# A change to a kernel

A Trainium2 kernel in raw Bass. Each change is traced through the code before it is run; then its result is given, and at the end why.

## The inputs

From the reference program:

~~~python
D_MODEL = 1024
BATCH = 1
SEQ = 1024
DEPTH = 2
CHUNK = 64
HEAD_DIM = 64
N_MIXERS = 2
SWA_Q_HEADS = 16
SWA_KV_HEADS = 4
SWA_WINDOW = 128
SWA_WIN_CHUNKS = SWA_WINDOW // CHUNK
FOX_HEADS = 16
FOX_QBLOCK = 128
D_FF = -(-8 * D_MODEL // (3 * 256)) * 256
ROPE_THETA = 10000.0
RMS_EPS = 1e-6
NEG_INF = -1e30
N_A_LAYERS = (DEPTH + 1) // 2
N_B_LAYERS = DEPTH // 2
kernel_name = "hybrid_swa_sink_fox_trunk"
_drawn_inputs = setup_inputs
def setup_inputs(seed: int = 0) -> dict:
    key = jax.random.key(seed)
    ks = jax.random.split(key, 16)
    f32 = jnp.float32
    D = D_MODEL
    swa_in_w = (SWA_Q_HEADS + 2 * SWA_KV_HEADS) * HEAD_DIM
    fox_in_w = 3 * FOX_HEADS * HEAD_DIM + FOX_HEADS
    x = jax.random.normal(ks[0], (BATCH, SEQ, D), f32)
    norm_mix = 1.0 + 0.05 * jax.random.normal(ks[1], (DEPTH, D), f32)
    norm_ffn = 1.0 + 0.05 * jax.random.normal(ks[2], (DEPTH, D), f32)
    swa_w_in = jax.random.normal(ks[3], (N_A_LAYERS, D, swa_in_w), f32) * D ** -0.5
    swa_sinks = jax.random.normal(ks[4], (N_A_LAYERS, SWA_Q_HEADS), f32)
    swa_w_out = jax.random.normal(ks[5], (N_A_LAYERS, SWA_Q_HEADS * HEAD_DIM, D), f32) * (SWA_Q_HEADS * HEAD_DIM) ** -0.5
    fox_w_in = jax.random.normal(ks[6], (N_B_LAYERS, D, fox_in_w), f32) * D ** -0.5
    fox_f_bias = (jnp.linspace(1.0, 6.0, FOX_HEADS, dtype=f32)[None, :]
                  + 0.1 * jax.random.normal(ks[7], (N_B_LAYERS, FOX_HEADS), f32))
    fox_w_out = jax.random.normal(ks[8], (N_B_LAYERS, FOX_HEADS * HEAD_DIM, D), f32) * (FOX_HEADS * HEAD_DIM) ** -0.5
    ffn_w_gate_up = jax.random.normal(ks[9], (DEPTH, D, 2 * D_FF), f32) * D ** -0.5
    ffn_w_down = jax.random.normal(ks[10], (DEPTH, D_FF, D), f32) * D_FF ** -0.5
    norm_final = 1.0 + 0.05 * jax.random.normal(ks[11], (D,), f32)
    return {"x": x, "norm_mix": norm_mix, "norm_ffn": norm_ffn,
            "swa_w_in": swa_w_in, "swa_sinks": swa_sinks, "swa_w_out": swa_w_out,
            "fox_w_in": fox_w_in, "fox_f_bias": fox_f_bias, "fox_w_out": fox_w_out,
            "ffn_w_gate_up": ffn_w_gate_up, "ffn_w_down": ffn_w_down,
            "norm_final": norm_final}
def setup_inputs(seed=0):
    import zlib
    import numpy as np
    out = dict(_drawn_inputs(seed))
    spreads = {}
    factors = {'swa_sinks': 8.0}
    for name, (base, spread) in spreads.items():
        noise = np.random.default_rng([zlib.crc32(name.encode()), seed]).standard_normal(out[name].shape)
        drawn = base * np.exp(spread * noise) if base else spread * noise
        out[name] = __import__('jax').numpy.asarray(drawn.astype(out[name].dtype))
    for name, factor in factors.items():
        out[name] = (out[name] * factor).astype(out[name].dtype)
    return out
~~~

## The kernel

This version passes the check below. Parts that the changes do not touch are left out, as marked.

~~~python
import numpy as np
from contextlib import ExitStack
import concourse.bass as bass
from concourse import mybir
FP32 = mybir.dt.float32
F32R = mybir.dt.float32r
BF16 = mybir.dt.bfloat16
ALU = mybir.AluOpType
ACT = mybir.ActivationFunctionType
AX = mybir.AxisListType
P = 128
SEQ = 1024
D = 1024
KD = D // P
TT = SEQ // P
HALF = SEQ // 2
HD = 64
CHUNK = 64
SWA_Q, SWA_KV = 16, 4
GQ = SWA_Q // SWA_KV
FOX_H = 16
# ... lines 22 to 24 left out
SWA_IN = (SWA_Q + 2 * SWA_KV) * HD // P
FOX_IN = 3 * FOX_H * HD // P
EPS = 1e-6
SCALE = HD ** -0.5
BIG = 1e30
def trunk(nc, x, norm_mix, norm_ffn, swa_w_in, swa_sinks, swa_w_out, fox_w_in, fox_f_bias, fox_w_out,
          w_gate_up, w_down, norm_final, rope, masks, out):
    ctx = ExitStack()
    with ctx:
        base = (nc.sbuf_base + 63) // 64 * 64
        def at(name, kib, shape, dt=FP32):
            return nc.alloc_sbuf_tensor_at(name, shape, dt, offset=base + int(kib * 1024))
        x_t = at("x_t", 0, [P, KD, SEQ])
# ... lines 38 to 41 left out
        h_hi = at("h_hi", 32, [P, KD, SEQ], F32R)
        h_lo = at("h_lo", 64, [P, KD, SEQ], F32R)
# ... lines 44 to 50 left out
        fox_first = [at("fox_first_q_hi", 112, [P, SEQ], F32R), at("fox_first_q_lo", 116, [P, SEQ], F32R),
                     at("fox_first_k", 120, [P, SEQ], F32R), at("fox_first_v_hi", 124, [P, TT, P], F32R),
# ... lines 53 to 60 stand in the diff
        hid_lo = at("hid_lo", 128, [P, 8, SEQ], F32R)
# ... lines 62 to 69 stand in the diff
        w_hi = [at(f"w_hi{i}", 168 + 4 * i, [P, KD, P], F32R) for i in range(2)]
        w_lo = [at(f"w_lo{i}", 176 + 4 * i, [P, KD, P], F32R) for i in range(2)]
        rstd = at("rstd", 184, [P, SEQ])
        ssq = at("ssq", 188, [P, SEQ])
# ... lines 74 to 79 stand in the diff
        small_at = [204 * 1024]
        def small(name, shape, dt=FP32):
# ... lines 82 to 86 left out
        ident = small("ident", [P, P])
# ... lines 88 to 90 left out
        ones = small("ones", [P, P])
        gains = small("gains", [P, 5, KD])
# ... lines 93 to 102 left out
        part_hi = [at(f"part_hi{i}", 136 + 4 * i, [P, SEQ], F32R) for i in range(2)]
        part_lo = [at(f"part_lo{i}", 144 + 4 * i, [P, SEQ], F32R) for i in range(2)]
# ... lines 105 to 108 left out
        psum = nc.alloc_psum_tensor("psum", [P, 8 * HALF], FP32)
        bank = [psum[:, i * HALF:(i + 1) * HALF] for i in range(8)]
        x_scr = nc.dram_tensor("x_scr", [P, KD, SEQ], FP32).ap()
        swa_qk = [nc.dram_tensor(f"swa_qk_{w}", [(SWA_Q + SWA_KV) * HD, SEQ], FP32).ap() for w in ("hi", "lo")]
        swa_v = [nc.dram_tensor(f"swa_v_{w}", [SWA_KV // 2, P, TT, P], FP32).ap() for w in ("hi", "lo")]
        fox_qk = [nc.dram_tensor(f"fox_qk_{w}", [2 * FOX_H * HD, SEQ], FP32).ap() for w in ("hi", "lo")]
        fox_v = [nc.dram_tensor(f"fox_v_{w}", [FOX_H // 2, P, TT, P], FP32).ap() for w in ("hi", "lo")]
        cum_scr = nc.dram_tensor("cum_scr", [FOX_H, SEQ], FP32).ap()
        def sem(name):
            return ctx.enter_context(nc.semaphore(name))
        w_loaded = [sem(f"w_loaded{i}") for i in range(2)]
        w_high = sem("w_high")
# ... lines 121 to 132 stand in the diff
        h_ready = sem("h_ready")
        hi_done = sem("hi_done")
        sq_done = sem("sq_done")
        sq_used = sem("sq_used")
        nat_done = sem("nat_done")
# ... lines 138 to 145 left out
        c_ready = sem("c_ready")
        part_high = sem("part_high")
        part_low = sem("part_low")
        value_high = sem("value_high")
        part_t = sem("part_t")
        stored = [sem(f"stored{i}") for i in range(2)]
# ... lines 152 to 161 left out
        x_stored = sem("x_stored")
# ... lines 163 to 173 left out
        def wait(eng, s, value):
            if not (isinstance(value, int) and value <= 0):
                eng.wait_ge(s, value)
# ... lines 177 to 187 left out
        class Attention:
            def __init__(self, name):
# ... lines 190 to 207 left out
                self.tiles = [(0, 1), (2, 3), (4,), (5,), (6,), (7,)] if self.fox else [(t,) for t in range(TT)]
# ... lines 209 to 215 stand in the diff
                self.unit_fills = sum(self.fills)
                self.groups = TT // 2 if self.fox else TT
# ... lines 218 to 237 left out
        O_BANK = 6
# ... lines 239 to 245 stand in the diff
                return 2 * pi + i // a.steps, i // a.steps, i % a.steps
            return None if last else (2 * pi + 2, 0, i - 2 * a.steps)
        def a_done(a, pi, i, first):
# ... lines 249 to 254 left out
        def rows(e):
            return slice(e * HD, (e + 1) * HD)
# ... lines 257 to 260 left out
        def fox_pieces(blocks, tb, p):
            at0, found = 0, []
# ... lines 263 to 271 left out
        w_in_view = {"swa": swa_w_in[0].rearrange("(k p) n -> p k n", p=P),
# ... lines 273 to 277 left out
        x_view = x[0].rearrange("(t p) d -> t p d", p=P)
        out_view = out[0].rearrange("(t p) d -> t p d", p=P)
        @block.sync
        def _(sp):
            def load_w(c, p, src, n=KD):
                wait(sp, w_split, c - 1)
                sp.dma_start(w_raw[p][:, 0:n, :], src).then_inc(w_loaded[p], 16)
            def strip(view, m):
                return view[:, :, bass.ds(m * P, P)]
# ... lines 287 to 289 left out
            def load_qk(a, u, e):
                hi, lo = a.qk
                wait(sp, a.qk_done, a.steps * (u - 1))
                if a.fox:
                    q_hi, q_lo, k = fox_operands(u, e)[:3]
                    for r in range(2):
                        sp.dma_start(q_hi[rows(r), :].bitcast(FP32), hi[bass.ds(u * HD, HD), :]).then_inc(a.qk_in[e], 16)
                        sp.dma_start(k[rows(r), :].bitcast(FP32), a.qk[r][bass.ds((FOX_H + u) * HD, HD), :])\
                            .then_inc(a.qk_in[e], 16)
                    sp.dma_start(q_lo[rows(0), :].bitcast(FP32), lo[bass.ds(u * HD, HD), :]).then_inc(a.qk_in[e], 16)
# ... lines 300 to 311 stand in the diff
                if a.fox:
                    for src, dst in zip(a.v, fox_operands(u, e)[3:]):
                        sp.dma_start(dst[:, :, :].bitcast(FP32),
                                     src[bass.ds(pi, 1)].rearrange("a p t d -> (a p) t d"))\
# ... lines 316 to 324 left out
            def load_ffn(layer, c0):
                for cg, cd, t0, n in ff_phases(c0):
# ... lines 327 to 329 left out
                    with sp.Fori(0, KD // 2) as i:
                        for p in range(2):
                            load_w(cd + 2 * i + p, p,
                                   dn_view[layer][:, t0:t0 + n, bass.ds((2 * i + p) * P, P)], n)
            def attention_loads(a):
                if a.fox:
                    sp.wait_ge(gate_stored, 16)
# ... lines 337 to 346 stand in the diff
                if not a.fox:
# ... lines 348 to 356 left out
                sp.wait_ge(a.pv_done, a.groups * a.units)
# ... lines 358 to 377 stand in the diff
                load_out_w(C_O0, w_out_view["swa"], i)
            load_ffn(0, C_F0)
            load_w(C_A1, 0, strip(w_in_view["fox"], 0))
# ... lines 381 to 383 left out
            sp.dma_start(wf_raw[:, :, :], w_in_view["fox"][:, :, f0:f0 + FOX_H]).then_inc(gate_in, 16)
            sp.dma_start(f_bias[:, :], fox_f_bias.rearrange("a h -> h a"), allow_slow_non_contiguous=True).then_inc(gate_in, 16)
# ... lines 386 to 393 left out
            for p in range(2):
# ... lines 395 to 401 stand in the diff
                pool.wait_ge(a.inv_done, n + 1)
# ... lines 403 to 408 left out
                else:
                    sc = score[sl][:, :].rearrange("p (g w) -> p g w", g=GQ)
                    nc.gpsimd.tensor_tensor(sc, sc, inv_l[sl][:, :].unsqueeze(2).to_broadcast([P, GQ, 2 * P]),
                                            ALU.mult).then_inc(a.norm_done, 1)
# ... lines 413 to 424 left out
            def sum_squares(c0, k):
                def pair(i, first):
                    for p in range(2):
                        for h in range(2):
                            n = 16 * k + 4 * i + 2 * p + h
                            pool.wait_ge(sq_done, n + 1)
                            wait(pool, sq_used, n)
                            if first and p == 0:
                                nc.gpsimd.tensor_copy(ssq[:, half(h)], sq[h][:, :]).then_inc(sq_used, 1)
                            else:
                                nc.gpsimd.tensor_tensor(ssq[:, half(h)], ssq[:, half(h)], sq[h][:, :], ALU.add)\
                                    .then_inc(sq_used, 1)
                pair(0, True)
                with pool.Fori(1, KD // 2) as i:
                    pair(i, False)
            def rope_cosine(c):
# ... lines 441 to 446 stand in the diff
                rope_cosine(c)
            attention(swa)
# ... lines 449 to 454 left out
        def _(act):
            def high(c, p):
                act.wait_ge(w_loaded[p], 8 * (c - p) + 16)
# ... lines 458 to 482 stand in the diff
                        .then_inc(stored[p], 16)
            def exps(a, u, e, s):
# ... lines 485 to 500 left out
            def probs_high(a, u, e, s):
                g = a.group(s)
                par = g % 2
                wait(act, a.pv_done, a.groups * u + g - 1)
                for j, blocks in enumerate(a.blocks[s]):
# ... lines 506 to 512 left out
                    else:
                        nc.scalar.activation(swa_p_hi[par][:, j, :], tb, ACT.Copy).then_inc(a.ph_done, 1)
# ... lines 515 to 546 left out
            def update(c0, k, store=False, final=False):
                def pair(i, ahead=True):
                    for p in range(2):
                        c = c0 + 2 * i + p
                        m = 2 * i + p
                        for h in range(2):
# ... lines 553 to 555 left out
                            xs = x_t[:, bass.ds(m, 1), half(h)]
                            dst = (x_fin if final else h_hi)[:, bass.ds(m, 1), half(h)]
# ... lines 558 to 574 left out
            def ffn(layer, c0, k):
                for gi, (cg, cd, t0, n) in enumerate(ff_phases(c0)):
                    def pair(j):
                        tile = FT * layer + t0 + j
                        for h in range(2):
                            act.wait_ge(evac_done, 2 * (cg + 2 * j) + h + 1)
# ... lines 581 to 583 left out
                        for h in range(2):
                            act.wait_ge(prod_done, 2 * tile + h + 1)
                            apart(act)
                            nc.scalar.activation(hid_hi[:, bass.ds(j, 1), half(h)], work_b[:, half(h)].unsqueeze(1),
                                                 ACT.Copy).then_inc(hid_hi_done, 1)
# ... lines 589 to 595 left out
                    else:
                        with act.Fori(0, n) as j:
                            pair(j)
                    if gi < len(FF_GROUPS) - 1:
# ... lines 600 to 605 stand in the diff
            act.dma_start(gains[:, 2:3, :], norm_mix[1:2].rearrange("a (k p) -> p a k", p=P), allow_slow_non_contiguous=True).then_inc(const_in, 16)
# ... lines 607 to 641 stand in the diff
            ffn(0, C_F0, 1)
            update(ff_phases(C_F0)[-1][1], 1, store=True)
            norm_root(2)
# ... lines 645 to 657 stand in the diff
            nc.scalar.activation(gate[5][:, :], gate[4][:, :], ACT.Ln).then_inc(gate_a, 1)
            with act.Fori(1, 4) as i:
                fox_in_pair(i, -1.0)
            act.wait_ge(gate_v, GATE_STEPS)
# ... lines 662 to 672 stand in the diff
            ffn(1, C_F1, 3)
            update(ff_phases(C_F1)[-1][1], 3, final=True)
# ... lines 675 to 679 left out
        def _(dve):
            V = nc.vector
            def low(c, p):
                dve.wait_ge(w_high, c + 1)
                V.tensor_tensor(w_lo[p][:, :, :], w_raw[p][:, :, :], w_hi[p][:, :, :].bitcast(FP32), ALU.subtract)\
                    .then_inc(w_split, 1)
# ... lines 686 to 698 left out
            def norm_diag(k):
                norm_factor(k)
                V.tensor_tensor(diag[:, :, :], ident[:, :].unsqueeze(1).to_broadcast([P, TT, P]),
                                nat_y[:, :].unsqueeze(2).to_broadcast([P, TT, P]), ALU.mult).then_inc(diag_done, 1)
# ... lines 703 to 720 left out
            def scores(a, u, e, s):
# ... lines 722 to 740 left out
                for g in range(GQ):
                    at0 = g % 2 * HALF + g // 2 * 2 * P
                    V.tensor_tensor_reduce(out=score[sl][:, g * 2 * P + w0:(g + 1) * 2 * P],
                                           in0=ps[:, at0 + w0:at0 + 2 * P],
                                           in1=band[:, :, :].rearrange("p a b -> p (a b)")[:, w0:2 * P],
                                           scale=SCALE, scalar=sinks[:, GQ * u + g:GQ * u + g + 1],
# ... lines 747 to 751 left out
            def inverse(a, u, e, s):
                n = a.count(u, s)
                sl = a.ring(e, s)
                dve.wait_ge(a.exp_done, n + 1)
                if a.fox:
                    m = len(a.tiles[s])
                    V.reciprocal(inv_l[sl][:, 0:m], psum_l[sl][:, 0:m]).then_inc(a.inv_done, 1)
                else:
                    V.tensor_tensor(psum_l[sl][:, :], psum_l[sl][:, :], sink_e[sl][:, :], ALU.add)\
                        .then_inc(a.sum_done, 1)
                    dve.wait_ge(a.sum_done, n + 1)
                    V.reciprocal(inv_l[sl][:, :], psum_l[sl][:, :]).then_inc(a.inv_done, 1)
            def probs_low(a, u, e, s):
                par = a.group(s) % 2
                for j, blocks in enumerate(a.blocks[s]):
# ... lines 767 to 774 left out
                    else:
                        V.tensor_tensor(swa_p_lo[par][:, j, :], tb, swa_p_hi[par][:, j, :].bitcast(FP32),
                                        ALU.subtract).then_inc(a.t_free, 1)
            def result_low(a, u, e, s, pi):
# ... lines 779 to 781 left out
                if a.fox:
                    at0 = (rows(e), bass.ds(pi, 1), slice(2 * P * g, 2 * P * (g + 1)))
                    V.tensor_tensor(o_lo[at0], pb[rows(e), 0:2 * P].unsqueeze(1), o_hi[at0].bitcast(FP32),
                                    ALU.subtract).then_inc(a.o_free, 1)
                else:
                    for r in range(2):
                        at0 = (rows(r), slice(2 * u, 2 * u + 2), slice(s * P, (s + 1) * P))
                        last = V.tensor_tensor(o_lo[at0],
                                               pb.rearrange("p (a b q) -> p a b q", a=2, b=2)[rows(r), :, r, :],
                                               o_hi[at0].bitcast(FP32), ALU.subtract)
                    last.then_inc(a.o_free, 1)
# ... lines 793 to 802 stand in the diff
                if last:
# ... lines 804 to 815 left out
            def update(c0, k, back=None, ahead_last=True, final=False, plain=False):
                def pair(i, ahead=True, back_sem=None):
                    if back_sem is not None:
                        dve.wait_ge(back_sem, 16)
                    for p in range(2):
                        c = c0 + 2 * i + p
                        m = 2 * i + p
                        for h in range(2):
                            dve.wait_ge(mm_done, 2 * c + h + 1)
                            xs = x_t[:, bass.ds(m, 1), half(h)]
                            V.tensor_tensor(xs, bank[2 * p + h].unsqueeze(1), xs, ALU.add).then_inc(evac_done, 1)
                        if not (plain or final):
                            for h in range(2):
                                n = 16 * k + 4 * i + 2 * p + h
                                dve.wait_ge(hi_done, n + 1)
                                xs = x_t[:, bass.ds(m, 1), half(h)]
# ... lines 832 to 847 left out
            def ffn(layer, c0, k):
                for gi, (cg, cd, t0, n) in enumerate(ff_phases(c0)):
                    def pair(j):
# ... lines 851 to 861 left out
                        for h in range(2):
                            dve.wait_ge(silu_done, 2 * tile + h + 1)
                            dve.wait_ge(evac_done, 2 * (c + 1) + h + 1)
# ... lines 865 to 878 left out
                    else:
                        with dve.Fori(0, n) as j:
                            pair(j)
# ... lines 882 to 905 stand in the diff
                if not first:
                    dve.wait_ge(c_ready, c)
                scale_half(c, 0, work_a, bank[2 * p])
# ... lines 909 to 912 left out
                dve.wait_ge(evac_done, 2 * c + 2)
# ... lines 914 to 919 left out
                V.tensor_tensor(work_b[:, :], work_b[:, :], rope_sin[:, :], ALU.mult).then_inc(sin_done, 1)
                dve.wait_ge(sin_done, c + 1)
                dve.wait_ge(cos_done, c + 1)
                if not first:
                    dve.wait_ge(part_low, c)
                V.tensor_tensor(work_c[:, :], rope_part[:, :], work_b[:, :], ALU.add).then_inc(c_ready, 1)
# ... lines 926 to 932 left out
            dve.wait_ge(c_ready, SWA_IN - 2)
# ... lines 934 to 993 left out
            for t in range(TT):
# ... lines 995 to 997 left out
                V.tensor_scalar(out_tile[t % 2][:, :], psum[:, t % 2 * D:(t % 2 + 1) * D], nat_y[:, t:t + 1], None,
                                ALU.mult).then_inc(out_ready, 1)
        @block.tensor
        def _(pe):
            T = nc.tensor
            def chunk(c, p, n, mh, ml, ready=None, after=None):
                pe.wait_ge(w_split, c + 1)
                for h in range(2):
                    wait(pe, evac_done, 2 * c + h - 3)
                    for k in range(n):
# ... lines 1008 to 1011 left out
                        last = T.matmul(bank[2 * p + h], w_lo[p][:, k, :], mh[:, k, half(h)], start=False,
                                        stop=k == n - 1)
                    last.then_inc(mm_done, 1)
# ... lines 1015 to 1025 stand in the diff
            def norm_bc(k):
                pe.wait_ge(diag_done, k_diag(k) + 1)
                for h in range(2):
                    T.matmul(bank[6 + h], ones[:, :], diag[:, 4 * h:4 * h + 4, :], start=True, stop=True)\
                        .then_inc(bc_done, 1)
            def k_diag(k):
# ... lines 1032 to 1038 stand in the diff
                        norm_bc(norm)
                chunk(c0, 0, n, mh, ml, ready, after0)
                chunk(c0 + 1, 1, n, mh, ml, None, after1)
            def values_t(c, before):
                pe.wait_ge(evac_done, 2 * c + 2)
                for h in range(2):
                    pe.wait_ge(part_low, before)
# ... lines 1046 to 1067 left out
            def h_wait(base):
                def ready(h, k):
                    pe.wait_ge(h_ready, base + 2 * k + h + 1)
                return ready
            def qk(a, u, e, s):
                n = a.count(u, s)
                at0 = s % 2 * SEQ
# ... lines 1075 to 1118 left out
            def pv(a, u, e, s, pi):
# ... lines 1120 to 1123 left out
                wait(pe, a.o_free, a.groups * u + g)
# ... lines 1125 to 1138 left out
            def pair_pe(a, pi, first, last):
                for i in range(2 * a.steps):
                    u, e, s = a_step(a, pi, i, last)
                    transposes(a, u, e, s)
                    if ahead := a_step(a, pi, i + a.ahead["qk"], last):
                        qk(a, *ahead)
                    if done := a_done(a, pi, i, first):
                        pv(a, *done)
# ... lines 1147 to 1152 stand in the diff
                    qk(a, 0, 0, s)
# ... lines 1154 to 1162 left out
            def ffn(layer, c0, h_base, k):
                for gi, (cg, cd, t0, n) in enumerate(ff_phases(c0)):
                    if gi == 0:
                        linear(cg, n, KD, h_hi, h_lo, h_wait(h_base), norm=k)
                        linear_rest(cg, n, KD, h_hi, h_lo)
                    else:
                        linear_rest(cg, n, KD, h_hi, h_lo, first=0)
                    def hid_wait(h, kk, t0=t0):
# ... lines 1171 to 1189 stand in the diff
            attention(swa)
            out_projection(swa, C_O0)
            ffn(0, C_F0, TT, 1)
            linear(C_A1, FOX_IN // 2, KD, h_hi, h_lo, h_wait(TT + 2 * KD), norm=2)
            pe.wait_ge(gate_w, 2)
            for h in range(2):
                for k in range(KD):
                    dst = bank[4 + h][0:FOX_H, :]
# ... lines 1198 to 1208 left out
            pe.wait_ge(evac_done, 2 * C_END)
            for t in range(TT):
                if t >= 2:
                    pe.wait_ge(out_ready, t - 1)
                for k in range(KD):
                    at0 = t % 2 * D + k * P
# ... lines 1215 to 1218 left out
def _constants():
# ... lines 1220 to 1228 left out
    masks = np.concatenate([np.eye(P), previous, own, causal], axis=1).astype(np.float32)
    return rope, masks
def kernel(**inputs):
# ... lines 1232 to 1234 left out
    rope, masks = _constants()
# ... lines 1236 to 1249 left out
~~~

## The check

Each version is built for the chip and then run in the instruction-level simulator with its race detector on. The run must end, and the outputs must be finite and agree with the reference within bounds. A version can fail by a data race, a semaphore race, a deadlock, NaN or inf, wrong values, a read of memory that it has not written, or a refusal by the build. The simulator fills memory that was never written with NaN and refuses most reads of bytes that still belong to an earlier tile.

## Change 1, to the kernel above

~~~diff
--- before.py
+++ after.py
@@ -53,8 +53,8 @@
                      at("fox_first_v_lo", 156, [P, TT, P], F32R)]
         swa_q_hi = [at("swa_q_hi0", 16, [P, 2, SEQ], F32R), at("swa_q_hi1", 64, [P, 2, SEQ], F32R)]
         swa_q_lo = [at("swa_q_lo0", 24, [P, 2, SEQ], F32R), at("swa_q_lo1", 72, [P, 2, SEQ], F32R)]
-        swa_k_hi = [at("swa_k_hi0", 192, [P, SEQ], F32R), at("swa_k_hi1", 80, [P, SEQ], F32R)]
-        swa_k_lo = [at("swa_k_lo0", 196, [P, SEQ], F32R), at("swa_k_lo1", 84, [P, SEQ], F32R)]
+        swa_k_hi = [at("swa_k_hi0", 152, [P, SEQ], F32R), at("swa_k_hi1", 80, [P, SEQ], F32R)]
+        swa_k_lo = [at("swa_k_lo0", 156, [P, SEQ], F32R), at("swa_k_lo1", 84, [P, SEQ], F32R)]
         o_hi = at("o_hi", 96, [P, KD, SEQ], F32R)
         o_lo = at("o_lo", 128, [P, KD, SEQ], F32R)
         hid_hi = at("hid_hi", 96, [P, 8, SEQ], F32R)
@@ -62,8 +62,8 @@
         rope_cos = at("rope_cos", 96, [P, SEQ])
         rope_sin = at("rope_sin", 100, [P, SEQ])
         rope_part = at("rope_part", 116, [P, SEQ])
-        start_sq = at("start_sq", 104, [P, KD, P])
-        start_x = [at(f"start_x{i}", 108 + 4 * i, [P, D]) for i in range(2)]
+        start_sq = [at(f"start_sq{i}", 104 + 12 * i, [P, KD, P]) for i in range(2)]
+        start_x = [at(f"start_x{i}", (108, 112, 120, 124)[i], [P, D]) for i in range(4)]
         gate = [at(f"gate{i}", 96 + 4 * i, [FOX_H, SEQ]) for i in range(8)]
         out_tile = [at(f"out_tile{i}", 96 + 4 * i, [P, D]) for i in range(2)]
         w_raw = [at(f"w_raw{i}", 160 + 4 * i, [P, KD, P]) for i in range(2)]
@@ -74,6 +74,7 @@
         work_a = at("work_a", 192, [P, SEQ])
         work_b = at("work_b", 196, [P, SEQ])
         work_c = at("work_c", 200, [P, SEQ])
+        start_h = [at(f"start_h{i}", 196 + 4 * i, [P, KD, P]) for i in range(2)]
         diag = at("diag", 196, [P, TT, P])
         sq = [at(f"sq{i}", 192 + 2 * i, [P, HALF]) for i in range(2)]
         cum_all = [at(f"cum_all{i}", 192 + 4 * i, [P, SEQ]) for i in range(2)]
@@ -121,12 +122,16 @@
         w_split = sem("w_split")
         mm_done = sem("mm_done")
         evac_done = sem("evac_done")
+        ident_in = sem("ident_in")
+        gain_in = sem("gain_in")
+        ones_ready = sem("ones_ready")
         const_in = sem("const_in")
         rope_in = sem("rope_in")
         const_ready = sem("const_ready")
-        xin_loaded = [sem(f"xin_loaded{i}") for i in range(2)]
+        xin_loaded = [sem(f"xin_loaded{i}") for i in range(4)]
         xin_t = sem("xin_t")
         start_copy = sem("start_copy")
+        start_square = sem("start_square")
         start_gain = sem("start_gain")
         start_hi = sem("start_hi")
         start_sum = sem("start_sum")
@@ -209,7 +214,7 @@
                 self.steps = len(self.tiles)
                 self.rings = 6 if self.fox else 4
                 self.ahead = dict(qk=4, scores=4, exps=3, inverse=3, norm=3) if self.fox else \
-                    dict(qk=3, scores=3, exps=2, inverse=2, norm=2)
+                    dict(qk=3, scores=3, exps=2, inverse=1, norm=1)
                 self.blocks = [[[(0, 0, 1), (1, 0, 2)]], [[(2, 0, 3)], [(3, 0, 4)]]] + \
                     [[[(t, 0, 4)], [(t, 4, t - 3)]] for t in range(4, TT)] if self.fox else [[0, 1]] * TT
                 self.fills = [len(b) for b in self.blocks]
@@ -239,7 +244,7 @@
         swa, fox = Attention("swa"), Attention("fox")
         cum_in = [sem(f"fox_cum_in{e}") for e in range(2)]
         swa_row = sem("swa_row")
-        N_CONST = 9
+        N_CONST = 7
         GATE_STEPS = 14
         def a_step(a, pi, i, last):
             if i < 2 * a.steps:
@@ -300,12 +305,17 @@
                     wait(sp, a.max_done, a.steps * (u - 1))
                     sp.dma_start(cum_all[e][:, :], cum_scr[bass.ds(u, 1), :].to_broadcast([P, SEQ])).then_inc(cum_in[e], 16)
                     return
-                for src, q_dst, k_dst in ((hi, swa_q_hi, swa_k_hi), (lo, swa_q_lo, swa_k_lo)):
-                    sp.dma_start(q_dst[e][:, :, :].bitcast(FP32),
+                load_q(a, u, e)
+                load_k(a, u, e)
+            def load_q(a, u, e):
+                for src, dst in zip(a.qk, (swa_q_hi, swa_q_lo)):
+                    sp.dma_start(dst[e][:, :, :].bitcast(FP32),
                                  src[2 * u * P:(2 * u + 2) * P, :].rearrange("(a p) n -> p a n", p=P))\
                         .then_inc(a.qk_in[e], 16)
+            def load_k(a, u, e):
+                for src, dst in zip(a.qk, (swa_k_hi, swa_k_lo)):
                     for r in range(2):
-                        sp.dma_start(k_dst[e][rows(r), :].bitcast(FP32),
+                        sp.dma_start(dst[e][rows(r), :].bitcast(FP32),
                                      src[(SWA_Q + u) * HD:(SWA_Q + u + 1) * HD, :]).then_inc(a.qk_in[e], 16)
             def load_v(a, u, e, pi):
                 wait(sp, a.pv_done, a.groups * (u - 1))
@@ -337,10 +347,8 @@
                     sp.wait_ge(stored[0], 16 * SWA_IN + 32 * (FOX_H + 2) // 2)
                     load_unit(a, 0, 0, 0)
                 else:
-                    for p in range(2):
-                        sp.wait_ge(stored[p], 16 * (SWA_IN - 2))
-                    sp.wait_ge(x_stored, 16)
-                    load_qk(a, 0, 0)
+                    sp.wait_ge(stored[0], 16 * (SWA_Q // 2 + 2))
+                    load_k(a, 0, 0)
                 sp.wait_ge(mm_done, 2 * (C_O1 if a.fox else C_O0))
                 for p in range(2):
                     sp.wait_ge(stored[p], 16 * (SWA_IN + (FOX_IN if a.fox else 0)))
@@ -358,20 +366,24 @@
                 k = 2 if a.fox else 0
                 sp.dma_start(x_t[:, 0:2, :], x_scr[:, 0:2, :]).then_inc(x_back[k], 16)
                 sp.dma_start(x_t[:, 2:KD, :], x_scr[:, 2:KD, :]).then_inc(x_back[k + 1], 16)
-            sp.dma_start(ident[:, :], masks[:, 0:P]).then_inc(const_in, 16)
-            sp.dma_start(start_x[0][:, :], x_view[0]).then_inc(xin_loaded[0], 16)
-            sp.dma_start(gains[:, 0:1, :], norm_mix[0:1].rearrange("a (k p) -> p a k", p=P), allow_slow_non_contiguous=True).then_inc(const_in, 16)
-            sp.dma_start(start_x[1][:, :], x_view[1]).then_inc(xin_loaded[1], 16)
-            load_w(0, 0, strip(w_in_view["swa"], 0))
-            load_w(1, 1, strip(w_in_view["swa"], 1))
-            for t in range(2, TT):
-                sp.wait_ge(xin_t, t - 1)
-                sp.dma_start(start_x[t % 2][:, :], x_view[t]).then_inc(xin_loaded[t % 2], 16)
+            sp.dma_start(ident[:, :], masks[:, 0:P]).then_inc(ident_in, 16)
+            for t in range(TT):
+                if t >= 4:
+                    sp.wait_ge(xin_t, t - 3)
+                sp.dma_start(start_x[t % 4][:, :], x_view[t]).then_inc(xin_loaded[t % 4], 16)
+                if t == 4:
+                    load_w(0, 0, strip(w_in_view["swa"], 0))
+                if t == 6:
+                    load_w(1, 1, strip(w_in_view["swa"], 1))
             sp.dma_start(rope_cos[:, :], rope[0]).then_inc(rope_in, 16)
             sp.dma_start(rope_sin[:, :], rope[1]).then_inc(rope_in, 16)
             with sp.Fori(1, SWA_IN // 2) as i:
                 for p in range(2):
                     load_w(2 * i + p, p, strip(w_in_view["swa"], 2 * i + p))
+            sp.wait_ge(x_stored, 16)
+            for p in range(2):
+                sp.wait_ge(stored[p], 32)
+            load_q(swa, 0, 0)
             load_out_w(C_O0, w_out_view["swa"], 0)
             attention_loads(swa)
             with sp.Fori(1, KD // 2) as i:
@@ -395,7 +407,7 @@
                 sp.wait_ge(out_stored[p], 16 * TT // 2)
         @block.gpsimd
         def _(pool):
-            nc.gpsimd.memset(ones[:, :], 1.0).then_inc(const_ready, 1)
+            nc.gpsimd.memset(ones[:, :], 1.0).then_inc(ones_ready, 1)
             def norm_probs(a, u, e, s):
                 n = a.count(u, s)
                 sl = a.ring(e, s)
@@ -441,6 +453,11 @@
                 pool.wait_ge(evac_done, 2 * c + 2)
                 wait(pool, c_ready, c)
                 nc.gpsimd.tensor_tensor(rope_part[:, :], work_a[:, :], rope_cos[:, :], ALU.mult).then_inc(cos_done, 1)
+            for t in range(TT):
+                pool.wait_ge(start_copy, t + 1)
+                wait(pool, start_sum, t - 1)
+                xs = x_t[:, :, t * P:(t + 1) * P]
+                nc.gpsimd.tensor_tensor(start_sq[t % 2][:, :, :], xs, xs, ALU.mult).then_inc(start_square, 1)
             pool.wait_ge(rope_in, 32)
             rope_cosine(0)
             with pool.Fori(1, SWA_IN - 2) as c:
@@ -458,25 +475,30 @@
                 wait(act, mm_done, 2 * c - 2)
                 nc.scalar.activation(w_hi[p][:, :, :], w_raw[p][:, :, :], ACT.Copy).then_inc(w_high, 1)
             def norm_root(k):
-                act.wait_ge(nat_done, k + 1)
+                if k:
+                    act.wait_ge(nat_done, k)
+                else:
+                    act.wait_ge(start_sum, TT)
                 nc.scalar.activation(nat_y[:, :], bank[5][:, 0:TT], ACT.Sqrt, bias=eps_c[:, :], scale=1.0 / D)\
                     .then_inc(sd_done, 1)
             def norm_spread(k):
                 for h in range(2):
                     act.wait_ge(bc_done, 2 * k + h + 1)
                     nc.scalar.activation(rstd[:, half(h)], bank[6 + h], ACT.Copy).then_inc(rstd_ready, 1)
-            def part_high_out(m, p, before, scale, s, value, dst, row):
+            def part_high_of(p, before, scale, s, value):
                 act.wait_ge(s, value)
                 wait(act, stored[p], 16 * (before - p))
                 nc.scalar.activation(part_hi[p][:, :], work_c[:, :], ACT.Copy, scale=scale).then_inc(part_high, 1)
-                act.wait_ge(part_low, before + 1)
-                for t, d in ((part_hi, dst[0]), (part_lo, dst[1])):
-                    act.dma_start(d[bass.ds(row * P, P), :], t[p][:, :].bitcast(FP32)).then_inc(stored[p], 16)
-            def value_high_out(m, p, before, t_before, dst):
+            def value_high_of(p, before, t_before):
                 act.wait_ge(stored[p], 16 * (before - p))
                 for h in range(2):
                     act.wait_ge(part_t, 2 * t_before + h + 1)
                     nc.scalar.activation(part_hi[p][:, half(h)], bank[4 + h], ACT.Copy).then_inc(value_high, 1)
+            def store_part(p, before, dst, m):
+                act.wait_ge(part_low, before + 1)
+                for t, d in ((part_hi, dst[0]), (part_lo, dst[1])):
+                    act.dma_start(d[bass.ds(m * P, P), :], t[p][:, :].bitcast(FP32)).then_inc(stored[p], 16)
+            def store_value(p, before, dst, m):
                 act.wait_ge(part_low, before + 1)
                 for t, d in ((part_hi, dst[0]), (part_lo, dst[1])):
                     act.dma_start(d[bass.ds(m, 1)].rearrange("a p t d -> (a p) (t d)"), t[p][:, :].bitcast(FP32))\
@@ -600,6 +622,7 @@
                         with act.Fori(0, KD // 2) as i:
                             for p in range(2):
                                 high(cd + 2 * i + p + 2, p)
+            act.dma_start(gains[:, 0:1, :], norm_mix[0:1].rearrange("a (k p) -> p a k", p=P), allow_slow_non_contiguous=True).then_inc(gain_in, 16)
             act.dma_start(band[:, :, :], masks[:, P:3 * P].rearrange("p (a b) -> p a b", a=2)).then_inc(const_in, 16)
             act.dma_start(causal[:, :], masks[:, 3 * P:4 * P]).then_inc(const_in, 16)
             act.dma_start(gains[:, 1:2, :], norm_ffn[0:1].rearrange("a (k p) -> p a k", p=P), allow_slow_non_contiguous=True).then_inc(const_in, 16)
@@ -607,35 +630,41 @@
             act.dma_start(gains[:, 3:4, :], norm_ffn[1:2].rearrange("a (k p) -> p a k", p=P), allow_slow_non_contiguous=True).then_inc(const_in, 16)
             act.dma_start(gains[:, 4:5, :], norm_final.rearrange("(a k p) -> p a k", a=1, p=P), allow_slow_non_contiguous=True).then_inc(const_in, 16)
             act.dma_start(sinks[:, :], swa_sinks.to_broadcast([P, SWA_Q])).then_inc(const_in, 16)
+            def start_high(t):
+                act.wait_ge(start_gain, t + 1)
+                nc.scalar.activation(h_hi[:, :, t * P:(t + 1) * P], start_h[t % 2][:, :, :], ACT.Copy)\
+                    .then_inc(start_hi, 1)
             for t in range(TT):
                 ps = psum[:, t % 2 * D:(t % 2 + 1) * D].rearrange("p (k q) -> p k q", q=P)
                 act.wait_ge(xin_t, t + 1)
                 nc.scalar.activation(x_t[:, :, t * P:(t + 1) * P], ps, ACT.Copy).then_inc(start_copy, 1)
-                act.wait_ge(start_copy, 2 * t + 1)
-                wait(act, start_sum, t)
-                nc.scalar.activation(start_sq[:, :, :], x_t[:, :, t * P:(t + 1) * P], ACT.Square)\
-                    .then_inc(start_copy, 1)
-                act.wait_ge(start_gain, t + 1)
-                nc.scalar.activation(h_hi[:, :, t * P:(t + 1) * P],
-                                     work_c[:, :].rearrange("p (k q) -> p k q", q=P), ACT.Copy).then_inc(start_hi, 1)
+                if t > 0:
+                    start_high(t - 1)
             high(0, 0)
+            start_high(TT - 1)
             high(1, 1)
-            act.wait_ge(start_copy, 2 * TT)
+            act.wait_ge(start_copy, TT)
             act.dma_start(x_scr[:, :, :], x_t[:, :, :]).then_inc(x_stored, 16)
             norm_root(0)
             norm_spread(0)
-            def swa_rope_pair(i, scale):
+            def swa_rope_pair(i, scale, first=False):
                 for p in range(2):
                     c = 2 * i + p
                     high(c + 2, p)
-                    part_high_out(c, p, c, scale, c_ready, c + 1, swa_qk, c)
-            swa_rope_pair(0, -1.0)
+                    if not (first and p == 0):
+                        store_part(1 - p, c - 1, swa_qk, c - 1)
+                    part_high_of(p, c, scale, c_ready, c + 1)
+            swa_rope_pair(0, -1.0, True)
             with act.Fori(1, 4) as i:
                 swa_rope_pair(i, -1.0)
             swa_rope_pair(4, 1.0)
-            for p in range(2):
-                high(12 + p, p)
-                value_high_out(p, p, 10 + p, p, swa_v)
+            high(12, 0)
+            store_part(1, 9, swa_qk, 9)
+            value_high_of(0, 10, 0)
+            high(13, 1)
+            store_value(0, 10, swa_v, 0)
+            value_high_of(1, 11, 1)
+            store_value(1, 11, swa_v, 1)
             act.wait_ge(x_stored, 16)
             attention(swa)
             update(C_O0, 0)
@@ -645,13 +674,15 @@
             norm_spread(2)
             act.wait_ge(gate_in, 32)
             nc.scalar.activation(wf_hi[:, :, :], wf_raw[:, :, :], ACT.Copy).then_inc(gate_w, 1)
-            def fox_in_pair(i, scale):
+            def fox_in_pair(i, scale, first=False):
                 for p in range(2):
                     m = 2 * i + p
                     c = C_A1 + m
                     high(c + 2, p)
-                    part_high_out(m, p, SWA_IN + m, scale, evac_done, 2 * c + 2, fox_qk, m)
-            fox_in_pair(0, -1.0)
+                    if not (first and p == 0):
+                        store_part(1 - p, SWA_IN + m - 1, fox_qk, m - 1)
+                    part_high_of(p, SWA_IN + m, scale, evac_done, 2 * c + 2)
+            fox_in_pair(0, -1.0, True)
             act.wait_ge(gate_v, 4)
             nc.scalar.activation(gate[3][:, :], gate[2][:, :], ACT.Exp).then_inc(gate_a, 1)
             act.wait_ge(gate_v, 5)
@@ -662,11 +693,19 @@
             act.dma_start(cum_scr[:, :], gate[7][:, :]).then_inc(gate_stored, 16)
             with act.Fori(4, 8) as i:
                 fox_in_pair(i, 1.0)
-            with act.Fori(0, 4) as i:
+            def value_pair(i, first=False):
                 for p in range(2):
                     m = 2 * i + p
                     high(C_A1 + 16 + m + 2, p)
-                    value_high_out(m, p, SWA_IN + 16 + m, 2 + m, fox_v)
+                    if first and p == 0:
+                        store_part(1, SWA_IN + 15, fox_qk, 15)
+                    else:
+                        store_value(1 - p, SWA_IN + 16 + m - 1, fox_v, m - 1)
+                    value_high_of(p, SWA_IN + 16 + m, 2 + m)
+            value_pair(0, True)
+            with act.Fori(1, 4) as i:
+                value_pair(i)
+            store_value(1, SWA_IN + FOX_IN - 1, fox_v, FOX_H // 2 - 1)
             act.wait_ge(x_stored, 16 * (KD + 1))
             attention(fox)
             update(C_O1, 2)
@@ -793,10 +832,12 @@
             def pair_dve(a, pi, first, last):
                 for i in range(2 * a.steps):
                     u, e, s = a_step(a, pi, i, last)
+                    if not a.fox and (ahead := a_step(a, pi, i + a.ahead["inverse"], last)):
+                        inverse(a, *ahead)
                     probs_low(a, u, e, s)
                     if ahead := a_step(a, pi, i + a.ahead["scores"], last):
                         scores(a, *ahead)
-                    if ahead := a_step(a, pi, i + a.ahead["inverse"], last):
+                    if a.fox and (ahead := a_step(a, pi, i + a.ahead["inverse"], last)):
                         inverse(a, *ahead)
                     if done := a_done(a, pi, i, first):
                         result_low(a, *done)
@@ -882,24 +923,25 @@
                     if gi < len(FF_GROUPS) - 1:
                         update(cd, None, plain=True)
             V.memset(eps_c[:, :], EPS)
+            def start_low(t):
+                dve.wait_ge(start_hi, t + 1)
+                V.tensor_tensor(h_lo[:, :, t * P:(t + 1) * P], start_h[t % 2][:, :, :],
+                                h_hi[:, :, t * P:(t + 1) * P].bitcast(FP32), ALU.subtract).then_inc(h_ready, 1)
+            dve.wait_ge(gain_in, 16)
+            for t in range(TT):
+                dve.wait_ge(start_copy, t + 1)
+                wait(dve, h_ready, t - 1)
+                V.tensor_tensor(start_h[t % 2][:, :, :], x_t[:, :, t * P:(t + 1) * P],
+                                gains[:, 0, :].unsqueeze(2).to_broadcast([P, KD, P]), ALU.mult).then_inc(start_gain, 1)
+                if t > 0:
+                    start_low(t - 1)
+            low(0, 0)
+            start_low(TT - 1)
+            low(1, 1)
             dve.wait_ge(const_in, 16 * N_CONST)
             V.tensor_copy(ident_bf[:, :], ident[:, :]).then_inc(const_ready, 1)
             V.tensor_copy(causal_bf[:, :], causal[:, :]).then_inc(const_ready, 1)
             V.tensor_scalar(sinks[:, :], sinks[:, :], -1.0, None, ALU.mult).then_inc(const_ready, 1)
-            for t in range(TT):
-                wc = work_c[:, :].rearrange("p (k q) -> p k q", q=P)
-                dve.wait_ge(start_copy, 2 * t + 1)
-                wait(dve, h_ready, t)
-                V.tensor_tensor(wc, x_t[:, :, t * P:(t + 1) * P], gains[:, 0, :].unsqueeze(2).to_broadcast([P, KD, P]), ALU.mult)\
-                    .then_inc(start_gain, 1)
-                dve.wait_ge(start_copy, 2 * t + 2)
-                V.tensor_reduce(ssq[:, t * P:(t + 1) * P], start_sq[:, :, :].rearrange("p k q -> p q k"),
-                                AX.X, ALU.add).then_inc(start_sum, 1)
-                dve.wait_ge(start_hi, t + 1)
-                V.tensor_tensor(h_lo[:, :, t * P:(t + 1) * P], wc,
-                                h_hi[:, :, t * P:(t + 1) * P].bitcast(FP32), ALU.subtract).then_inc(h_ready, 1)
-            low(0, 0)
-            low(1, 1)
             norm_diag(0)
             dve.wait_ge(rstd_ready, 2)
             def swa_rope_strip(c, p, first=False, before=-1.0):
@@ -1015,11 +1057,7 @@
                     if after:
                         after(h)
             def norm_sums(k):
-                if k == 0:
-                    pe.wait_ge(start_sum, TT)
-                    pe.wait_ge(const_ready, 4)
-                else:
-                    pe.wait_ge(sq_used, 16 * k)
+                pe.wait_ge(sq_used, 16 * k)
                 for t in range(TT):
                     last = T.matmul(bank[5][:, t:t + 1], ssq[:, t * P:(t + 1) * P], ones[:, 0:1], start=True, stop=True)
                 last.then_inc(nat_done, 1)
@@ -1032,7 +1070,7 @@
                 return k
             def linear(c0, pairs, n, mh, ml, ready=None, norm=None):
                 def after0(h):
-                    if norm is not None and h == 0:
+                    if norm and h == 0:
                         norm_sums(norm)
                 def after1(h):
                     if norm is not None and h == 0:
@@ -1147,6 +1185,7 @@
                 if last:
                     pv(a, 2 * pi + 1, 1, a.steps - 1, pi)
             def attention(a):
+                pe.wait_ge(const_ready, 3)
                 pe.wait_ge(evac_done, 2 * (C_O1 if a.fox else C_O0))
                 pe.wait_ge(rstd_ready, 6 if a.fox else 2)
                 for s in range(a.ahead["qk"]):
@@ -1171,19 +1210,31 @@
                         pe.wait_ge(hid_ready, 2 * (FT * layer + t0 + kk) + h + 1)
                     linear(cd, KD // 2, n, hid_hi, hid_lo, hid_wait)
                     linear_rest(cd, KD // 2, n, hid_hi, hid_lo)
-            pe.wait_ge(const_in, 16 * N_CONST)
+            def start_sums(t):
+                pe.wait_ge(start_square, t + 1)
+                for k in range(KD):
+                    last = T.matmul(bank[5][:, t:t + 1], start_sq[t % 2][:, k, :], ones[:, 0:1], start=k == 0,
+                                    stop=k == KD - 1)
+                last.then_inc(start_sum, 1)
+            pe.wait_ge(ident_in, 16)
+            pe.wait_ge(ones_ready, 1)
             for t in range(TT):
-                pe.wait_ge(xin_loaded[t % 2], 16 * (t // 2 + 1))
+                pe.wait_ge(xin_loaded[t % 4], 16 * (t // 4 + 1))
                 if t >= 2:
-                    pe.wait_ge(start_copy, 2 * (t - 2) + 1)
+                    pe.wait_ge(start_copy, t - 1)
                 for k in range(KD):
                     at0 = t % 2 * D + k * P
-                    last = T.transpose(psum[:, at0:at0 + P], start_x[t % 2][:, k * P:(k + 1) * P], ident[:, :])
+                    last = T.transpose(psum[:, at0:at0 + P], start_x[t % 4][:, k * P:(k + 1) * P], ident[:, :])
                 last.then_inc(xin_t, 1)
-            pe.wait_ge(start_copy, 2 * TT - 1)
+                if t >= 2:
+                    start_sums(t - 2)
+            pe.wait_ge(start_copy, TT)
             def start_wait(h, k):
                 if k == 0:
                     pe.wait_ge(h_ready, 4 * h + 4)
+                    if h == 1:
+                        start_sums(TT - 2)
+                        start_sums(TT - 1)
             linear(C_A0, SWA_IN // 2, KD, h_hi, h_lo, start_wait, norm=0)
             linear_rest(C_A0, 5, KD, h_hi, h_lo)
             value_chunks(C_A0 + 10, 1, SWA_IN - 2)
~~~

### Trace

1. The hunks in order.
   - `swa_k_hi0`/`swa_k_lo0` move from 192/196 to 152/156.
   - `start_sq` gets two slots (104, 116). `start_x` gets four (108, 112, 120, 124). `start_h` is new at 196/200.
   - New semaphores are `ident_in`, `gain_in`, `ones_ready` and `start_square`, and `xin_loaded` has four entries.
   - SWA lookahead for inverse and norm becomes 1, and `N_CONST` becomes 7.
   - `load_qk` is split into `load_q` and `load_k`, which are issued earlier.
   - SP start loads are reordered.
   - Pool now does the squares.
   - ACT store helpers are split, so each store but the last of each phase is issued one strip later.
   - DVE runs `inverse` before `probs_low` for SWA, and its start loop is skewed.
   - PE sums squares straight into bank 5. `norm_sums(0)` is gone, and `attention` waits for `const_ready` 3.

2. Can a `start_x` slot be overwritten early? Tile 4 waits for `xin_t` 1, which is the transpose of tile 0. Tile 7 waits for 4, which is tile 3. PE waits for `xin_loaded[t % 4]` at 16*(t//4+1): 16 for t=0..3 and 32 for t=4..7. Each slot has one load in flight, so the counts are unambiguous. The bytes 104..128 split into sq0, x0, x1, sq1, x2, x3 without overlap, and the rope tables sit at 96 and 100.

3. PSUM in the start. Transposes of t use banks 0-1 or 2-3. For t=2 PE waits for `start_copy` 1, and for t=7 it waits for 6, so the copy of t-2 has finished. `start_copy` now gets one increment per tile, and the waits `t - 1`, `t + 1` and `TT` agree with that.

4. Squares. Pool at t waits for `start_copy` t+1 and `start_sum` t-1. For t=2 that is sums(0), for t=7 it is sums(5). PE issues sums(5) in its trip t=7, which needs `start_square` 6, already supplied. Sums(6) and sums(7) come in `start_wait` at h=1, k=0. Square 7 needs only sums(5), so there is no cycle. Both operands are in SBUF, legal for GpSimd.

5. Is the new sum correct? `start_sq[:, k, :]` is stationary with features on partitions, and the moving operand is a column of ones. Eight matmuls with `start=k == 0` give one sum per token in column t of bank 5. The start flag clears bits for the whole bank but not data, and each column's group ends before the next begins, so earlier columns survive. `ones_ready` covers the memset.

6. `start_h`. DVE at t waits for `h_ready` t-1, meaning `start_low(t-2)` finished, and that had waited for `start_hi` t-1. So ACT and DVE readers of the slot are both done. The tail is ACT `high(0, 0)`, `start_high(7)`, against DVE `low(0, 0)`, `start_low(7)`. `low(0, 0)` needs `w_high` 1, issued before, and `start_high(7)` needs `start_gain` 8, issued before. PE at h=1 waits for `h_ready` 8, which arrives. `diag` at 196 is written after `start_low(6)` and `start_low(7)`.

7. `rope_part` at 116 now shares bytes with `start_sq[1]`. Pool writes it after `evac_done` 2, which needs chunk 0's second `mm_done`. PE issued sums(7) before those matmuls, and matmuls complete in program order, so the read is over.

8. Norm counting. `norm_root(0)` waits for `start_sum` 8. `norm_sums` runs first for k=1, so `nat_done` reaches k at norm k, and the new wait is `nat_done` k. `if norm and h == 0` skips zero only, while `after1` still sends `norm_bc(0)`. `ssq` is no longer written in the start, and its next use begins with Pool's `tensor_copy`.

9. Constants. ACT issues band, causal, gains 1 to 4 and sinks on `const_in`: seven, matching `N_CONST`. DVE reads `ident` without a wait on `ident_in`. Its `start_copy` waits follow ACT, which follows `xin_t`, and PE had waited for `ident_in`. Gains 0 has `gain_in`. `const_ready` now ends at 3. The only printed wait for 4 was removed; any in left-out lines cannot be seen.

10. Delayed stores. Does `part_high_of` overwrite an unstored part? Strip 2 waits for `stored[0]` 32. Strip 0's two DMAs are issued in step 1, so it arrives. Strip 3 waits for `stored[1]` 32, and strip 1 is stored in step 2. Value 0 waits for `stored[0]` 160, from strips 0,2,4,6,8. Value 1 waits for `stored[1]` 160, and strip 9's store precedes it. Both totals are 192, as `SWA_IN` requires.

11. Can the delay deadlock? At strip c ACT does `high(c + 2)`, waits for `part_low` c, then makes the high part of c. `part_low` c is strip c-1's, whose high part was issued a step earlier. `high(13, 1)` now precedes store 10; it needs chunk 11's matmuls, and store 10 does not feed those. The left-out DVE lines are not guessed at.

12. Fox stores. m=0 waits for 192. The first value pair stores row 15 with `before` 27, and `value_high_of(0, 28, 2)` needs 448, which is 192 + 8*32. Stores of values use m-1, and the last has `before` 35 and index 7. The gate steps between pairs 0 and 1 wait for `gate_v`, which printed lines do not tie to strip 1's store.

13. Early `load_q`. It writes 16..32, inside `x_t`. `x_stored` 16 closes the DMA read. `stored[p]` 32 means strips 0 and 1 are in DRAM, which are exactly rows 0..255. Reaching that passed `c_ready` and `cos_done`, so Pool's squares and DVE's gain reads are also past. The count cannot be met by strip 2, which waits for 32 first. SP has queued weights through chunk 11 by then, so no chunk starves.

14. `load_k` waits for `stored[0]` 160, so strip 8 has landed, and unit 0 reads rows 1024..1087 of it. Its total on `qk_in[0]` with `load_q` is six DMAs, as before. Parts end at 152, so 152..160 do not meet them. Aliases declared in the left-out lines cannot be checked.

15. The new k slot lies on `o_lo` indices 6 and 7 (128+24 to 160). Those are written for u=3 only, while slot 0 serves u=0 and u=2. DVE's result for u=3 follows that unit's pv on PE, which comes after every qk of u=2. Unit 1's k remains at 80/84. The overlap is harmless.

16. Lookahead 1. At DVE step i `inverse(i+1)` needs `exps(i+1)`, issued by ACT in step i-1 or the prologue. That needs `scores(i+1)`, from DVE step i-2 or the prologue. Norm(i+1) then precedes PE's transposes(i+1). At i=15 the next item is unit 2's step 0 through `a_step`. The ring of four is unchanged.

17. No fault stands. The riskiest new access is the k slot inside `o_lo`, closed by `slice(2 * u, 2 * u + 2)` together with PE order. Next is `load_q` into `x_t`, closed by `sp.wait_ge(stored[p], 32)` and the `x_stored` wait. The forecast is a pass, with the remaining risk in left-out waits or aliases.

Verdict before the run: it passes the check (chance of passing: 83 in 100).

### Result

The version passed the check.

## Why change 1 passed

A near version failed with a data race:

~~~text
RaceCondition: Single-core race (core 0)
WRITE(swa_k_hi0_86) without proper synchronization with prior op READ(work_a_121) which is DVE instruction #123, but this WRITE is only synchronized with DVE instructions through #122. The current op is SDMA packets on HWDGE queue of SP (qSPDynamicHW) engines 0,1,2,3,4,5,6,7,8,9,10,11,12,13,14,15 (#27 on engine 0).
Prior Instruction I-4093 : DVE TensorCopy wait:S[evac_done]>=20 out=[dt.float32@work_b_122_set:[[1024, 32], [1, 1024]]] in=[dt.float32@work_a_121_set+32768:[[1024, 32], [1, 1024]]] 
[cut]
~~~

From that version to this one:

~~~diff
--- before.py
+++ after.py
@@ -54,6 +54,6 @@
         swa_q_hi = [at("swa_q_hi0", 16, [P, 2, SEQ], F32R), at("swa_q_hi1", 64, [P, 2, SEQ], F32R)]
         swa_q_lo = [at("swa_q_lo0", 24, [P, 2, SEQ], F32R), at("swa_q_lo1", 72, [P, 2, SEQ], F32R)]
-        swa_k_hi = [at("swa_k_hi0", 192, [P, SEQ], F32R), at("swa_k_hi1", 80, [P, SEQ], F32R)]
-        swa_k_lo = [at("swa_k_lo0", 196, [P, SEQ], F32R), at("swa_k_lo1", 84, [P, SEQ], F32R)]
+        swa_k_hi = [at("swa_k_hi0", 152, [P, SEQ], F32R), at("swa_k_hi1", 80, [P, SEQ], F32R)]
+        swa_k_lo = [at("swa_k_lo0", 156, [P, SEQ], F32R), at("swa_k_lo1", 84, [P, SEQ], F32R)]
         o_hi = at("o_hi", 96, [P, KD, SEQ], F32R)
         o_lo = at("o_lo", 128, [P, KD, SEQ], F32R)
~~~

The weakest place is the early `load_k(a, 0, 0)`. Its guard is now `sp.wait_ge(stored[0], 16 * (SWA_Q // 2 + 2))`, which is 160: the ten DMAs of strips 0, 2, 4, 6 and 8. Strip 8 is then in DRAM, and rows 1024 to 1087 of unit 0 lie in it. Nothing in that wait covers strip 9's copies out of `work_a`.

`work_a` is at 192 and `work_b` at 196, 4 KiB each. With `swa_k_hi0` left at 192, the load writes bytes that DVE still uses for strip 9. The message names that pair: the write to `swa_k_hi0` against a DVE copy that reads `work_a` and waits for `evac_done` 20, which is 2*9 + 2.

The earlier passing kernel had the same addresses but waited for `stored[p]` 160 on both p. `stored[1]` at 160 includes strip 9, whose stores follow its rope work.

This version keeps the early load and moves the slots to 152 and 156. `part_lo[1]` ends at 152 and `w_raw[0]` starts at 160, so no printed buffer in use then meets them. `o_lo` indices 6 and 7 do, but `slice(2 * u, 2 * u + 2)` writes them only at u=3, after the last keys of slot 0 (u=2) are read.

The rule is from the code and the message: a load must be ordered after every reader of the bytes it overwrites.

On a chip. No chip run of this version is shown, and a pass in the simulator leaves that open.

The trace in hindsight. The forecast was right. Steps 14 and 15 decided it: they place the new slot behind the parts, and close its overlap with `o_lo` by unit 3. Neither asked why the slot had to leave 192, where the 160 on `stored[0]` does not cover strip 9's use of `work_a`.

Recounted: 160 and 192 on `stored`, 448 for the first fox value, 7 constants, six DMAs on `qk_in[0]`, 24 on `mm_done` for `high(13, 1)`.

Step 11 left DVE lines open, step 12 the link from `gate_v` to strip 1's store, step 9 an unseen wait for `const_ready`, step 14 unseen aliases. The clean run settles these for the simulator only.

To carry over. When a load is issued earlier behind a wait on one of two alternating semaphores, check which strips that count leaves uncovered, and whether the load's target shares bytes with scratch that those strips still read.
